# A change to a kernel

A Trainium2 kernel in Tile. Each change is traced through the code before it is run; then its result is given, and at the end why.

## The inputs

From the reference program:

~~~python
D_MODEL = 1024
BATCH = 1
SEQ = 512
DEPTH = 2
GRID_W = 64
CTX_LEN = 256
N_EVEN = (DEPTH + 1) // 2
N_ODD = DEPTH // 2
N_SUB = 3
D_FF = 2816
HEAD_DIM = 64
NA_HEADS = 12
NA_WIN_ROWS = 8
NA_WIN_COLS = 16
NA_QCOL_BLOCK = 16
NA_KCOL_BLOCK = 32
NA_W = NA_HEADS * HEAD_DIM
FNET_GROUPS = 4
FNET_GROUP_DIM = 64
FNET_W = FNET_GROUPS * FNET_GROUP_DIM
IN_EVEN = 3 * NA_W + FNET_W
MIX_EVEN = NA_W + FNET_W
GQA_Q_HEADS = 8
GQA_KV_HEADS = 2
GQA_Q_W = GQA_Q_HEADS * HEAD_DIM
GQA_KV_W = GQA_KV_HEADS * HEAD_DIM
SGU_GROUPS = 4
SGU_CHUNK = 128
SGU_GROUP_DIM = 128
SGU_W = SGU_GROUPS * SGU_GROUP_DIM
IN_ODD = GQA_Q_W + 2 * GQA_KV_W + 2 * SGU_W
MIX_ODD = GQA_Q_W + SGU_W
Q_BLOCK = 128
ROPE_THETA = 10000.0
EPS = 1e-6
NEG_INF = -1e30
kernel_name = "hybrid_natten_fnet_gqa_sgu_macaron_dit"
_drawn_inputs = setup_inputs
def setup_inputs(seed: int = 0) -> dict:
    key = jax.random.key(seed)
    ks = jax.random.split(key, 20)
    D = D_MODEL
    def nrm(k, shape, scale):
        return jax.random.normal(k, shape, jnp.float32) * scale
    return {
        "x": nrm(ks[0], (BATCH, SEQ, D), 1.0),
        "c": nrm(ks[1], (BATCH, D), 1.0),
        "ctx": nrm(ks[2], (BATCH, CTX_LEN, D), 1.0),
        "c_ctx": nrm(ks[3], (D,), 1.0),
        "norm_g": 1.0 + nrm(ks[4], (DEPTH, N_SUB, D), 0.02),
        "w_mod": nrm(ks[5], (DEPTH, D, N_SUB * 3 * D), 0.5 * D ** -0.5),
        "b_mod": nrm(ks[6], (DEPTH, N_SUB * 3 * D), 0.02),
        "ffn_w_gu": nrm(ks[7], (DEPTH, 2, D, 2 * D_FF), D ** -0.5),
        "ffn_w_down": nrm(ks[8], (DEPTH, 2, D_FF, D), D_FF ** -0.5),
        "w_in_ab": nrm(ks[9], (N_EVEN, D, IN_EVEN), D ** -0.5),
        "w_out_ab": nrm(ks[10], (N_EVEN, MIX_EVEN, D), MIX_EVEN ** -0.5),
        "qk_g_a": 1.0 + nrm(ks[11], (N_EVEN, 2, HEAD_DIM), 0.02),
        "rpb_a": nrm(ks[12], (N_EVEN, NA_HEADS, 2 * NA_WIN_ROWS - 1, 2 * NA_WIN_COLS - 1), 0.05),
        "w_in_cd": nrm(ks[13], (N_ODD, D, IN_ODD), D ** -0.5),
        "w_out_cd": nrm(ks[14], (N_ODD, MIX_ODD, D), MIX_ODD ** -0.5),
        "qk_g_d": 1.0 + nrm(ks[15], (N_ODD, 2, HEAD_DIM), 0.02),
        "v_g_c": 1.0 + nrm(ks[16], (N_ODD, SGU_W), 0.02),
        "w_s_c": nrm(ks[17], (N_ODD, SGU_GROUPS, SGU_CHUNK, SGU_CHUNK), SGU_CHUNK ** -0.5),
        "b_s_c": 1.0 + nrm(ks[18], (N_ODD, SGU_GROUPS, SGU_CHUNK), 0.02),
    }
def setup_inputs(seed=0):
    import zlib
    import numpy as np
    out = dict(_drawn_inputs(seed))
    spreads = {}
    factors = {'ctx': 2.768,
     'norm_g': 6.658,
     'qk_g_a': 8.0,
     'rpb_a': 26.195,
     'qk_g_d': 23.169,
     'v_g_c': 37.985,
     'b_s_c': 40.829}
    for name, (base, spread) in spreads.items():
        noise = np.random.default_rng([zlib.crc32(name.encode()), seed]).standard_normal(out[name].shape)
        drawn = base * np.exp(spread * noise) if base else spread * noise
        out[name] = __import__('jax').numpy.asarray(drawn.astype(out[name].dtype))
    for name, factor in factors.items():
        out[name] = (out[name] * factor).astype(out[name].dtype)
    return out
~~~

## The kernel

This version passes the check below. Parts that the changes do not touch are left out, as marked.

~~~python
import math
from itertools import cycle
from contextlib import ExitStack, contextmanager, nullcontext
import concourse.bass as bass
import concourse.tile as tile
from concourse import mybir
from concourse._compat import with_exitstack
from concourse.masks import make_identity
F32 = mybir.dt.float32
F32R = mybir.dt.float32r
I32 = mybir.dt.int32
BF16 = mybir.dt.bfloat16
# ... lines 13 to 15 left out
PSUM = bass.MemoryType.PSUM
DRAM = bass.MemoryType.DRAM
P = 128
D = 1024
KT = D // P
S = 512
CTX = 256
T = S + CTX
NTT = T // P
CHUNKS = ((4, 3, 3, 3, 3, 2, 2, 2), (3, 3, 3, 3, 3, 3, 2, 2))
NACT = 3
NSLOT = 6
NWM = 2
LC = (0, 1)
NDIRECT = (5, 3, 3, 3)
HD = 64
EPS = 1e-6
NA = 768
KEY0 = (0, 64, 192, 256)
LAT = (0, S)
CT = (S, CTX)
LA, LB = (0, 256), (256, 256)
@with_exitstack
def hybrid_backbone_kernel(ctx: ExitStack, tc: tile.TileContext, A: dict, out: bass.AP, stop=None):
    nc = tc.nc
    V, ACT, PE, POOL = nc.vector, nc.scalar, nc.tensor, nc.gpsimd
    const = ctx.enter_context(tc.tile_pool(name="const", bufs=1))
    big = ctx.enter_context(tc.tile_pool(name="big", bufs=1))
# ... lines 44 to 59 stand in the diff
    POOL.memset(ones, 1.0)
    ng = const.tile([P, 6, KT], F32, name="ng")
    bmod = const.tile([P, 2, 72], F32, name="bmod")
    mod = const.tile([P, 2, 2, 72], F32, name="mod")
    gsc = const.tile([P, 2, 6, KT], F32, name="gsc")
    hgt = const.tile([P, 2, 6, KT], F32, name="hgt")
    hh = big.tile([P, KT, T], F32R, tag="hh", name="hh")
    hl = big.tile([P, KT, T], F32R, tag="hl", name="hl")
    st = {"x": big.tile([P, KT, T], F32, tag="x", name="x")}
    def load_constants(pool, l, shape):
        name = ("ab", "cd")[l]
        g = pool.tile([P, 2], F32, name="gq")
        nc.sync.dma_start(g, A["gqk_" + name])
        V.tensor_scalar(g[:, 0:1], g[:, 0:1], HD ** -0.5, None, ALU.mult)
        res = [g]
        for a, sh in (("sel_", [P] + shape), ("bsel_", [32 + shape[1], shape[0], P])):
            o = pool.tile(sh, F32R, name=a + name)
            nc.gpsimd.dma_start(o, A[a + name])
            res.append(o)
        return res
# ... lines 80 to 85 stand in the diff
                try:
                    next(pending[0])
                except StopIteration:
                    pending.pop(0)
    def drain():
        while pending:
            pump()
    def load_silc(tiles, d0, n):
        for v, t in enumerate(tiles):
            nc.sync.dma_start(t, A["cb"][:, v, d0:d0 + n])
            ACT.activation(t, t, AF.Silu)
        return tiles
    def mod_row(w, junk, silc, vecs, outs, behind=()):
        for v in vecs:
            if v == 1:
                POOL.tensor_tensor(w, w, silc[v], op=ALU.mult)
                ACT.activation(w, w, AF.Copy, accum_out=outs[v])
                continue
            with issue_after(behind):
                V.tensor_tensor_reduce(junk, w, silc[v], 1.0, 0.0, ALU.mult, ALU.add, outs[v])
    def mod_finish(l, s, kind, vecs, k0=0, k1=8):
        m0 = s * 24 + kind * 8
        for v in vecs:
            md = mod[:, l, v, m0 + k0:m0 + k1]
            V.tensor_tensor(md, md, bmod[:, l, m0 + k0:m0 + k1], op=ALU.add)
            if kind == 1:
# ... lines 112 to 125 stand in the diff
            for n, (l, s, kind, vecs) in enumerate(items):
# ... lines 127 to 139 stand in the diff
                            for v in vecs:
                                md = mod[:, l, v, m - 7:m + 1]
                                V.tensor_tensor(md, md, state["part"][:, v], op=ALU.add)
                            mod_finish(l, s, kind, vecs)
                    jobs.append(job)
        return jobs
    def sqrt_table():
        d = sm.tile([P, 1], F32, tag="warm", name="warm")
        tc.keep_in_program_order(ACT.activation(d, ones[:, 0:1], AF.Sqrt))
    def rsqrt_sqrt(y, v, pool, shape, tag):
        t = pool.tile(shape, F32, tag=tag, name=tag)
        ACT.activation(y, v, AF.Sqrt)
        V.reciprocal(y, y)
        V.tensor_tensor(t, y, y, op=ALU.mult)
        V.tensor_tensor(t, t, v, op=ALU.mult)
        V.tensor_scalar(t, t, -0.5, 1.5, ALU.mult, ALU.add)
        V.tensor_tensor(y, y, t, op=ALU.mult)
# ... lines 157 to 159 left out
        for _ in range(3):
# ... lines 161 to 163 left out
    class Norm:
        def __init__(self, c0, n, l, s, eng=POOL, room=None):
            self.c0, self.n, self.l, self.s, self.eng = c0, n, l, s, eng
            self.room = room or (lambda: sm.tile([P, 512], F32, tag="t2", name="t2"))
            self.acc = sm.tile([P, 512], F32, tag="nacc", name="nacc", bufs=2)
        def add(self, kt):
            xs = st["x"][:, kt, self.c0:self.c0 + self.n]
            if kt == 0:
                ACT.activation(self.acc[:, :self.n], xs, AF.Square)
            else:
                sq = self.room()
                ACT.activation(sq[:, :self.n], xs, AF.Square)
# ... lines 176 to 184 stand in the diff
            rsqrt_sqrt(y[:, :nt], ms[:, :nt], sm, [P, nt], "rt")
            self.dg = sm.tile([P, 512], F32, tag="t2", name="t2")
# ... lines 187 to 194 stand in the diff
            t = sm.tile([P, 512], F32, tag="t2", name="t2")
            V.scalar_tensor_tensor(t[:, :n], st["x"][:, kt, c0:c0 + n], gsc[:, v, l * 3 + s, kt:kt + 1], self.rb[:, :n], ALU.mult, ALU.mult)
            sh = mod[:, l, v, s * 24 + kt:s * 24 + kt + 1]
            hi = hh[:, kt, c0:c0 + n]
            ACT.activation(hi, t[:, :n], AF.Identity, bias=sh)
            V.scalar_tensor_tensor(hl[:, kt, c0:c0 + n], t[:, :n], sh, hi, ALU.add, ALU.subtract)
        def steps(self, w0=1, w1=2):
            for _ in range(w0):
                yield
            self.sums()
            for _ in range(w1):
                yield
            self.spread()
            for kt in range(KT):
                self.tile(kt)
    def wsplit(pool, r, bufs, tag="w"):
        n = r.shape[-1]
        h = pool.tile([P, n], F32R, tag=tag + "h", name="wh", bufs=bufs)
        lo = pool.tile([P, n], F32R, tag=tag + "l", name="wl", bufs=bufs)
        ACT.copy(h, r)
        V.tensor_tensor(lo, r, h, op=ALU.subtract)
        return h, lo
    def wload(src, n=2048, parts=2):
        r = wraw.tile([P, 2048], F32, tag="wr", name="wr")
        nc.sync.dma_start(r[:, :n], src)
        return [r[:, i * n // parts:(i + 1) * n // parts] for i in range(parts)]
    def by_k(w, k=KT):
        h, lo = (a.rearrange("p (k c) -> p k c", k=k) for a in w)
        return [(h[:, i], lo[:, i]) for i in range(k)]
    def mm3(o, wh, wl, rh, rl, start, stop, again=False):
        PE.matmul(o, wh, rh, start=start, stop=False, skip_group_check=again)
        PE.matmul(o, wh, rl, start=False, stop=False, skip_group_check=again)
        return PE.matmul(o, wl, rh, start=False, stop=stop, skip_group_check=again)
    def issue_after(ins):
        return tc.issue_after(ins[0].ins) if ins else nullcontext()
    def mmh(o, w, kt, cs, c0, n, start, stop):
        mm3(o, w[kt][0][:, cs], w[kt][1][:, cs], hh[:, kt, c0:c0 + n], hl[:, kt, c0:c0 + n], start, stop)
# ... lines 232 to 238 stand in the diff
        n_all = T if with_ctx else S
        nh = n_all // 2
# ... lines 241 to 273 stand in the diff
                return [tuple(a.rearrange("p (k c) -> p k c", k=4)[:, i] for a in w) for i in range(4)]
            def lead_k(w):
                return [tuple(tuple(a[:, (kt % 2) * 256 + j * P:(kt % 2) * 256 + j * P + P] for a in w[kt // 2]) for j in range(2)) for kt in range(KT)]
            def act_tiles():
                return [fp.tile([P, T], F32R, tag="a" + q, name="a" + q, bufs=NACT) for q in "hl"]
            def finish(act, sg, q):
                ACT.copy(act[0][:, q], sg[:, q])
                V.tensor_tensor(act[1][:, q], sg[:, q], act[0][:, q], op=ALU.subtract)
            def activate(act, c0, g, u):
                n = g.shape[-1]
                sg = sg_tile()
                ACT.activation(sg[:, :n], g, AF.Silu)
                V.tensor_tensor(sg[:, :n], sg[:, :n], u, op=ALU.mult)
                ACT.copy(act[0][:, c0:c0 + n], sg[:, :n])
                V.tensor_tensor(act[1][:, c0:c0 + n], sg[:, :n], act[0][:, c0:c0 + n], op=ALU.subtract)
            def mmg(o, w, kt, c0, n, start, stop):
                mm3(o, w[0], w[1], hh[:, kt, c0:c0 + n], hl[:, kt, c0:c0 + n], start, stop)
            def gate_up(n):
                if n == S:
                    return [bank(), bank()]
                b = bank()
                return [b[:, :CTX], b[:, CTX:]]
            def gu(ft):
# ... lines 297 to 303 stand in the diff
                for c0, n in (LAT, CT) if with_ctx else (LAT,):
                    b = gate_up(n)
                    for j in range(2):
                        for kt in range(KT):
# ... lines 308 to 311 left out
            def lead(ws, each=None):
                acts = acts0
                for c0, n in (LAT, CT) if opening else (CT, LAT) if with_ctx else (LA, LB):
                    if n == S:
                        drain()
                    bs = [gate_up(n) for _ in ws]
                    for kt in range(KT):
                        if each is not None and n == S:
                            each(kt)
                        for w, b in zip(ws, bs):
                            for j in range(2):
                                mmg(b[j], w[kt][j], kt, c0, n, kt == 0 and (j == 0 or n == S), kt == KT - 1 and (j == 1 or n == S))
                        pump()
                    for act, b in zip(acts, bs):
                        activate(act, c0, *b)
                drain()
                return acts
            tblk = []
            pe_last, dve_last = [], []
            def combos():
                def tmp(tag):
                    return sm.tile([P, 512], F32, tag=tag, name="tsum", bufs=2)[:, :nh]
                def done(i, k, t):
                    ACT.copy(tblk[i][0][:, k], t)
                    V.tensor_tensor(tblk[i][1][:, k], t, tblk[i][0][:, k], op=ALU.subtract)
                def sums(e, o, first, *terms):
                    op = ALU.subtract
# ... lines 339 to 346 stand in the diff
                for k in range(4):
                    (b11, b12), (b21, b22) = bl[k]
                    a = tmp("nacc")
                    sums(V, a, b12, b11)
                    done(0, k, a)
                    b = tmp("t2")
                    sums(POOL, b, b22, b12)
                    done(2, k, b)
                for k in range(4):
                    (b11, b12), (b21, b22) = bl[k]
                    b = tmp("t2")
                    sums(V, b, b22, [x[:, k] for x in t1])
                    done(1, k, b)
                    a = tmp("nacc")
                    POOL.tensor_tensor(a, b21[0], b, op=ALU.subtract)
                    POOL.tensor_tensor(a, a, b21[1], op=ALU.add)
                    done(3, k, a)
            def gu_w(ft):
                a11, a21, a12, a22 = wload(A["wgs"][fi, ft - 3], 2048, 4)
                w11 = put(a11)
                f3 = s3_tile()
                POOL.tensor_tensor(f3, a11, a21, op=ALU.subtract)
                POOL.tensor_tensor(a21, a21, a22, op=ALU.add)
                s1 = put(a21)
                POOL.tensor_tensor(a11, a21, a11, op=ALU.subtract)
                s2 = put(a11)
                w12 = put(a12)
                POOL.tensor_tensor(a12, a12, a11, op=ALU.subtract)
# ... lines 375 to 386 left out
                sg = sg_tile()
# ... lines 388 to 399 left out
                dve_last[:] = [V.tensor_tensor(sg[:, H2], oc, u2, op=ALU.add)]
                ACT.activation(sg[:, H2], sg[:, H2], AF.Silu)
                product(od, s3, *tblk[2])
                dve_last[:] = [V.tensor_tensor(u2, od, u2, op=ALU.add)]
                V.tensor_tensor(x5, x5, u2, op=ALU.add)
                V.tensor_tensor(sg[:, H2], sg[:, H2], x5, op=ALU.mult)
                act = act_tiles()
                finish(act, sg, H2)
                product(oe, w22, *tblk[3])
                V.tensor_tensor(u2, oe, u2, op=ALU.add)
# ... lines 410 to 438 stand in the diff
            ft = 3
            state = {}
            def some_jobs(n):
                for _ in range(n):
                    if jobs:
                        jobs.pop(0)(fp, state, dve_last)
            rate = len(jobs) / (7 * (20 - ndirect) + 16 * (len(CHUNKS[fi > 0]) - 1))
# ... lines 446 to 451 left out
            for ci, nf in enumerate(CHUNKS[fi > 0]):
                while len(queue) < nf:
                    queue.append((gu if ft < ndirect else gu_w)(ft))
# ... lines 455 to 457 left out
                acts, queue = queue[:nf], queue[nf:]
                last = ci == len(CHUNKS[fi > 0]) - 1
                norms = {}
                if last:
# ... lines 462 to 476 stand in the diff
                    if norms:
                        nm = norms[vec_index(c0)]
                        nm.add(dt)
                        if dt == KT - 1:
                            pending.append(nm.steps(1, 3) if c0 == 0 else nm.steps(1, 3))
                    elif last:
                        nc.sync.dma_start(out[:, dt], st["x"][:, dt, :S])
                ws = []
                order = [(b, q) for b in range(KT) for q in (LAT, CT)]
                if last:
                    order = [(b, q) for q in (CT, LAT) for b in range(KT)]
                for b, q in order:
                    if q is CT and not with_ctx:
                        continue
                    if b == len(ws):
                        for r in wload(A["wdn%d_%d" % (min(fi, 1), ci)][max(fi - 1, 0), b // 4], 512 * nf, 4 if nf > 2 else 2):
# ... lines 493 to 498 stand in the diff
        junk = tiles[2][:, D:].bitcast(BF16)
        nc.sync.dma_start(ng, A["ng"])
        nc.sync.dma_start(bmod, A["bmod"])
        nl = Norm(*LAT, 0, 0, V)
        for kt in range(KT):
            nc.sync.dma_start(x[:, kt, :S], A["xT"][:, kt, :S])
            nl.add(kt)
        silc = load_silc([t[:, :D] for t in tiles[2:]], 0, D)
# ... lines 507 to 517 left out
            r = wraw.tile([P, 2048], F32, tag="wr", name="wr")
# ... lines 519 to 541 left out
        return lead([lead_k(w) for w in slots], each)
    FULL = slice(0, P)
    def head_rms(ap, q, sel, width, rows, first, last):
        for (c0, w), f, e in zip((LAT, CT), first, last):
# ... lines 546 to 548 left out
            sq = sm.tile([P, 512], F32, tag="nacc", name="nacc", bufs=2)
# ... lines 550 to 556 left out
    def rows_inverse(ap, nrow, nrow_c, e, rows, rr):
        parts = []
        used = 0
        for c0, w, n in ((0, S, nrow), (S, CTX, nrow_c)):
            parts.append((c0, w, n, used, used + n * w // e))
            used += n * w // e
        rs = ap.tile([nrow, T], F32, tag="rows", name="rows", bufs=1)
# ... lines 564 to 566 left out
        for c0, w, n, p0, p1 in parts:
# ... lines 568 to 571 left out
        for c0, w, n, p0, p1 in parts:
# ... lines 573 to 589 left out
    def weave(main, filler, share):
        done = 0.0
        given = 0.0
        alive = True
        for cost in main:
            done += cost
            while alive and given < share * done:
                try:
                    given += next(filler)
                except StopIteration:
# ... lines 600 to 611 stand in the diff
        order = []
        for d in range(KT + lag):
            if d < KT:
                order.append((d, 0))
            if d >= lag:
# ... lines 617 to 649 stand in the diff
                    if n == S:
                        drain()
                    b2 = bank2()
                    outs = [b2[:, :512], b2[:, 512:], bank()]
                    for kt in range(KT):
                        for w, o in zip(blocks, outs):
                            mmh(o[:, :n], w, kt, FULL, c0, n, kt == 0, kt == KT - 1)
                        pump()
# ... lines 658 to 663 stand in the diff
                    for kt in range(KT):
                        mmh(o[:, :n], w, kt, FULL, c0, n, kt == 0, kt == KT - 1)
                    ACT.copy(raws[3][:, c0:c0 + n], o[:, :n])
                for kt in range(KT):
                    nc.sync.dma_start(xd[:, kt], st["x"][:, kt])
                rr = rows_tile(ip, 4, bufs=1)
                def qk_norm(t):
                    rs = qk_raw[t]
                    rows = bank2()
# ... lines 673 to 706 left out
                for b in range(3):
                    b2 = bank2()
                    banks = [b2[:, :512], b2[:, 512:], bank()]
                    for hf, r in enumerate(wload(A["wv_ab"][b])):
                        w = split(r, 4)
                        for i in range(NTT):
                            o = banks[i // 2][:, (i % 2) * 256:(i % 2) * 256 + 256]
                            ts = slice(i * P, i * P + P)
# ... lines 715 to 724 left out
                drain()
# ... lines 726 to 729 left out
                def fourier():
                    cs_h, cs_l = wsplit(ip, wload(A["dft_c"], 256, 1)[0], 1, tag="dft")
                    fw = wload(A["wf_ab"])
                    for g in range(2):
# ... lines 734 to 745 left out
                        for i0 in (0, 3):
                            po = bank2()
                            for j in range(3):
                                ts = slice((i0 + j) * P, (i0 + j + 1) * P)
# ... lines 750 to 754 left out
                        pf = bank2()
                        for b, r in enumerate(wload(A["dft_l"][0]) + wload(A["dft_l"][1])):
                            m = split(r, 2)
                            for k in range(2):
                                i = (b % 2) * 2 + k
                                part = slice((b // 2) * P, (b // 2) * P + P)
# ... lines 761 to 763 left out
                        for q in range(4):
                            part = slice((q // 2) * P, (q // 2) * P + P)
# ... lines 766 to 774 left out
                fill = filler()
                def attention():
# ... lines 777 to 783 left out
                    def stage_s(u):
# ... lines 785 to 790 left out
                            bias = ip.tile([P, 4, 256], F32, tag="bias", name="bias", bufs=1)
# ... lines 792 to 796 left out
                        ps = bank()
# ... lines 798 to 816 left out
                    def stage_t(u):
                        ps = bank()
# ... lines 819 to 822 left out
                    def stage_p(u):
# ... lines 824 to 829 left out
                        po = keep[t, a][1]
# ... lines 831 to 845 left out
                    def stage_o(t):
                        al, ac = keep.pop(t)
                        ps = bank2()
# ... lines 849 to 854 left out
                    for i in range(nu + 2):
# ... lines 856 to 861 left out
                        if i >= 2:
                            stage_p(units[i - 2])
                            if late:
                                stage_o(late.pop())
                            if units[i - 2][1:] == (1, 4):
                                late.append(units[i - 2][0])
                        yield 0.85
                        if 1 <= i <= nu:
                            stage_t(units[i - 1])
                        yield 0.85
                    stage_o(late.pop())
                weave(attention(), fill, 0.85)
            xn = big.tile([P, KT, T], F32, tag="x", name="xn")
# ... lines 875 to 896 stand in the diff
                    b2 = bank2()
                    outs = [b2[:, :512], b2[:, 512:]] + [bank()] * (nb - 2)
                    for kt in range(KT):
# ... lines 900 to 908 stand in the diff
                for i in range(3):
                    w = split(qw[1] if i == 0 else qw[i - 1])
                    if i == 0:
                        qw = wload(A["wqkv_cd"][1])
                    o = bank()
                    for kt in range(KT):
                        mmh(o, w, kt, FULL, 0, S, kt == 0, kt == KT - 1)
                    ACT.copy(raws[3 + i], o)
                    head_rms(ip, raws[3 + i], sel[:, 2 + i], S, rows, (False, False), (i == 2, False))
                val = ip.tile([P, NTT, P], F32, name="val")
# ... lines 919 to 932 left out
                    rr = rows_tile(ip, 10, tag="raw", bufs=2)
# ... lines 934 to 963 left out
                def sgu(g, tails):
# ... lines 965 to 973 left out
                    ws = split(rs)
# ... lines 975 to 983 left out
                def sgu_tail(g, sv, u):
# ... lines 985 to 1000 left out
                    po = bank()
# ... lines 1002 to 1019 left out
                def attention():
# ... lines 1021 to 1043 left out
                    def stage_t(u):
                        s, b = keep[u]
                        ps = bank()
# ... lines 1047 to 1052 left out
                    def stage_p(u):
# ... lines 1054 to 1058 left out
                        sums, po = keep[t, a]
# ... lines 1060 to 1065 left out
                    def stage_o(t):
                        ps = bank()
# ... lines 1068 to 1072 left out
                    for i in range(nu + 2):
# ... lines 1074 to 1085 left out
                        yield 1.28
                    stage_o(late.pop())
                pending.append(qk_norm())
                tails = []
                for _ in sgu_all((0, 1), tails):
                    pump()
                drain()
                def filler():
                    yield from sgu_all((2, 3), tails)
                    while tails:
# ... lines 1096 to 1123 stand in the diff
        return np.ascontiguousarray(a)
    def lat(a):
        return a.reshape(8, 8, 8, -1).transpose(1, 0, 2, 3).reshape(512, -1)
    def blocks(w, n):
        k, m = w.shape
        return c(w.reshape(k // 128, 128, m // n, n).transpose(2, 1, 0, 3).reshape(m // n, 128, -1))
    def pairs(b):
        m, p, n = b.shape
# ... lines 1132 to 1146 left out
        for k, nf in enumerate(chunks):
# ... lines 1148 to 1165 left out
    bias = np.empty((12, 128, 3, 256), np.float32)
# ... lines 1167 to 1183 left out
    cs = np.zeros((128, 256))
# ... lines 1185 to 1230 left out
def kernel(stop=None, **inputs):
# ... lines 1232 to 1246 left out
~~~

## The check

Each version is built for the chip and then run in the instruction-level simulator with its race detector on. The run must end, and the outputs must be finite and agree with the reference within bounds. A version can fail by a data race, a semaphore race, a deadlock, NaN or inf, wrong values, a read of memory that it has not written, or a refusal by the build. The simulator fills memory that was never written with NaN and refuses most reads of bytes that still belong to an earlier tile. Tile gives a tile its slot at its first write; tiles of one tag take their slots in the order in which the code first writes them, while other ready work may be reordered; a deadlock over slots is found when the kernel is built.

## Change 1, to the kernel above

~~~diff
--- before.py
+++ after.py
@@ -44,16 +44,25 @@
     sm = ctx.enter_context(tc.tile_pool(name="sm", bufs=2))
     wraw = ctx.enter_context(tc.tile_pool(name="wraw", bufs=2))
     dram = ctx.enter_context(tc.tile_pool(name="dram", bufs=1, space=DRAM))
-    psum = {}
-    @contextmanager
-    def psum_pool(name, singles):
-        with tc.tile_pool(name=name, bufs=1, space=PSUM, reuse_waits="tile") as psum["pool"]:
-            psum["n"] = singles
-            yield
-    def bank():
-        return psum["pool"].tile([P, 512], F32, tag="ps", name="ps", bufs=psum["n"])
+    def opened(name, **kw):
+        es = ExitStack()
+        return es.enter_context(tc.tile_pool(name=name, bufs=1, reuse_waits="tile", **kw)), es.close
+    psum = {"a": ctx.enter_context(tc.tile_pool(name="psa", bufs=1, space=PSUM)), "n": 0}
+    def set_psum(name, kind):
+        if psum.get("kind") != kind:
+            if "close" in psum:
+                psum["close"]()
+            psum["kind"] = kind
+            psum["b"], psum["close"] = opened(name, space=PSUM)
+    def bank(part=None):
+        if part is None:
+            psum["n"] += 1
+            part = psum["n"] % 2
+        if psum["kind"] == "single" and part:
+            return psum["b"].tile([P, 512], F32, tag="pb", name="pb", bufs=4)
+        return psum["a"].tile([P, 512], F32, tag="ps", name="ps", bufs=4)
     def bank2():
-        return psum["pool"].tile([P, 1024], F32, tag="pb", name="pb", bufs=(8 - psum["n"]) // 2)
+        return psum["b"].tile([P, 1024], F32, tag="pp", name="pp", bufs=2)
     ident = const.tile([P, P], F32, name="ident")
     make_identity(nc, ident)
     ones = const.tile([P, P], F32, name="ones")
@@ -80,6 +89,7 @@
     def vec_index(col0):
         return 1 if col0 >= S else 0
     pending = []
+    down_last = []
     def pump(n=1):
         for _ in range(n):
             if pending:
@@ -112,14 +122,6 @@
                 V.scalar_tensor_tensor(gsc[:, v, l * 3 + s, k0:k1], md, 1.0, ng[:, l * 3 + s, k0:k1], ALU.add, ALU.mult)
             if kind == 2:
                 V.tensor_scalar(hgt[:, v, l * 3 + s, k0:k1], md, 0.5 if s != 1 else 1.0, None, ALU.mult)
-    def job_tiles(fp, kind=None):
-        if kind is None:
-            return [job_tiles(fp, k) for k in range(3)]
-        if kind == 0:
-            return [fp.tile([P, 512], F32, tag="silc%d" % v, name="silc", bufs=1) for v in range(2)]
-        if kind == 1:
-            return fp.tile([P, 512], F32, tag="wm", name="wm", bufs=NWM)
-        return fp.tile([P, 512], BF16, tag="junk", name="junk", bufs=1)
     def mod_jobs(items):
         jobs = []
         for hf in range(2):
@@ -127,13 +129,14 @@
                 for kt in range(8):
                     def job(fp, state, behind, l=l, s=s, kind=kind, vecs=vecs, kt=kt, hf=hf, n=n):
                         if n == 0 and kt == 0:
-                            state["silc"] = load_silc(job_tiles(fp, 0), hf * 512, 512)
+                            tiles = [fp.tile([P, 512], F32, tag="silc%d" % v, name="silc", bufs=1) for v in range(2)]
+                            state["silc"] = load_silc(tiles, hf * 512, 512)
                         if kt == 0 and hf == 1:
                             state["part"] = sm.tile([P, 2, 8], F32, tag="mpart", name="mpart")
                         m = s * 24 + kind * 8 + kt
-                        w = job_tiles(fp, 1)
+                        w = fp.tile([P, 512], F32, tag="wm", name="wm", bufs=NWM)
                         nc.sync.dma_start(w, A["wmod"][l, m, :, hf * 512:hf * 512 + 512])
-                        junk = job_tiles(fp, 2)
+                        junk = fp.tile([P, 512], BF16, tag="junk", name="junk", bufs=1)
                         outs = [state["part"][:, v, kt:kt + 1] if hf else mod[:, l, v, m:m + 1] for v in range(2)]
                         mod_row(w, junk, state["silc"], vecs, outs, behind)
                         if kt == 7 and hf:
@@ -176,9 +179,10 @@
                 self.eng.tensor_tensor(self.acc[:, :self.n], self.acc[:, :self.n], sq[:, :self.n], op=ALU.add)
         def sums(self):
             nt = self.n // P
-            ps = bank()
-            for i in range(nt):
-                PE.matmul(ps[:, i:i + 1], self.acc[:, i * P:(i + 1) * P], ones[:, 0:1], start=True, stop=True)
+            ps = bank(vec_index(self.c0))
+            with issue_after(down_last):
+                for i in range(nt):
+                    PE.matmul(ps[:, i:i + 1], self.acc[:, i * P:(i + 1) * P], ones[:, 0:1], start=True, stop=True)
             ms = sm.tile([P, 4], F32, tag="ms", name="ms")
             V.tensor_scalar(ms[:, :nt], ps[:, :nt], 1.0 / D, EPS, ALU.mult, ALU.add)
             y = sm.tile([P, 4], F32, tag="ry", name="ry")
@@ -187,8 +191,9 @@
             V.tensor_tensor(self.dg[:, :self.n].rearrange("p (a b) -> p a b", a=nt), ident[:, None, :].broadcast_to([P, nt, P]),
                             y[:, :nt, None].broadcast_to([P, nt, P]), op=ALU.mult)
         def spread(self):
-            self.rb = bank()
-            PE.matmul(self.rb[:, :self.n], ones, self.dg[:, :self.n], start=True, stop=True)
+            self.rb = bank(vec_index(self.c0))
+            with issue_after(down_last):
+                PE.matmul(self.rb[:, :self.n], ones, self.dg[:, :self.n], start=True, stop=True)
         def tile(self, kt):
             c0, n, l, s = self.c0, self.n, self.l, self.s
             v = vec_index(c0)
@@ -232,7 +237,37 @@
     def residual(ps_ap, dt, c0, n, l, s):
         xs = st["x"][:, dt, c0:c0 + n]
         return V.scalar_tensor_tensor(xs, ps_ap, hgt[:, vec_index(c0), l * 3 + s, dt:dt + 1], xs, ALU.mult, ALU.add)
-    def ffn(l, f, with_ctx, jobs=(), next_sub=None, opening=False):
+    def fill(w, src, eng=V):
+        h, lo = w
+        n = src.shape[-1]
+        ACT.copy(h[:, :n], src)
+        eng.tensor_tensor(lo[:, :n], src, h[:, :n], op=ALU.subtract)
+        return w
+    LEAD = V
+    def lead_ffn(fi):
+        lp, close = opened("lead%d" % fi, side="right")
+        ws = [[tuple(lp.tile([P, 512], F32R, name="lead" + q) for q in "hl") for _ in range(4)] for _ in range(3)]
+        def load():
+            for i in range(3):
+                for w, a in zip(ws[i], wload(A["wgl"][fi, i], 2048, 4)):
+                    fill(w, a, LEAD)
+                yield
+        return ws, close, load()
+    def lead_mixer(src, name):
+        lp, close = opened(name, side="right")
+        ws = [[lp.tile([P, 1024], F32R, name="lead" + q) for q in "hl"] for _ in src]
+        def load():
+            r = None
+            for w, (a, i) in zip(ws, src):
+                if i == 0:
+                    r = wload(a, 1024 * (a.shape[-1] // 1024), a.shape[-1] // 1024)
+                fill(w, r[i], LEAD)
+                if i == 1 or len(r) == 1:
+                    yield
+            rest.extend(r[src[-1][1] + 1:])
+        rest = []
+        return [by_k(w) for w in ws], close, load(), rest
+    def ffn(l, f, with_ctx, jobs=(), next_sub=None, opening=False, lead_in=None, lead_out=None):
         s = 0 if f == 0 else 2
         fi = l * 2 + f
         jobs = list(jobs)
@@ -241,33 +276,27 @@
         H1, H2 = slice(0, nh), slice(nh, n_all)
         TOP, BOT = slice(0, 4), slice(4, 8)
         nslot = NSLOT if jobs else 8
-        with psum_pool(f"pf{fi}", 8), tc.tile_pool(name=f"ffn{fi}", bufs=1, reuse_waits="tile") as fp:
+        set_psum(f"pf{fi}", "single")
+        pool_t = []
+        with tc.tile_pool(name=f"ffn{fi}", bufs=1, reuse_waits="tile") as fp:
             def slot():
                 return (fp.tile([P, 512], F32R, tag="wh", name="wh", bufs=nslot), fp.tile([P, 512], F32R, tag="wl", name="wl", bufs=nslot))
+            def open_t():
+                pool_t[:] = opened("t%d" % fi, side="right")
+            def tt(dt=F32R):
+                return pool_t[0].tile([P, 4 * nh], dt, tag="tt", name="tt", bufs=8)
+            def lead_slots():
+                ws = [slot() for _ in range(nslot)]
+                parts = []
+                for _ in range(4):
+                    t = tt()
+                    parts += [t[:, i * 512:(i + 1) * 512] for i in range(3)]
+                ws += [(parts[2 * i], parts[2 * i + 1]) for i in range(12 - nslot)]
+                return [ws[4 * i:4 * i + 4] for i in range(3)]
             def sg_tile():
                 return fp.tile([P, T], F32, tag="sg", name="sg", bufs=1)
             def s3_tile():
                 return fp.tile([P, 512], F32, tag="s3", name="s3", bufs=1)
-            per = 4 * nh // 512
-            nta = -(-2 * (12 - nslot) // per)
-            def ta():
-                return fp.tile([P, 4 * nh], F32R, tag="ta", name="ta", bufs=nta)
-            def tb(dt=F32R):
-                return fp.tile([P, 4 * nh], dt, tag="tb", name="tb", bufs=8 - nta)
-            def lead_slots():
-                ws = [slot() for _ in range(nslot)]
-                parts = []
-                for i in range(nta):
-                    t = early.pop() if i == 0 and len(early) > 1 else ta()
-                    parts += [t[:, i * 512:(i + 1) * 512] for i in range(per)]
-                ws += [(parts[2 * i], parts[2 * i + 1]) for i in range(12 - nslot)]
-                return [ws[4 * i:4 * i + 4] for i in range(3)]
-            def fill(w, src, eng=V):
-                h, lo = w
-                n = src.shape[-1]
-                ACT.copy(h[:, :n], src)
-                eng.tensor_tensor(lo[:, :n], src, h[:, :n], op=ALU.subtract)
-                return w
             def put(src):
                 return fill(slot(), src)
             def k4(w):
@@ -297,7 +326,7 @@
                 g0, u0, g1, u1 = (k4(put(a)) for a in wload(A["wgs"][fi, ft - 3], 2048, 4))
                 w = list(zip(g0 + g1, u0 + u1))
                 if opening and ft == 3:
-                    t = tb()
+                    t = tt()
                     act = [t[:, :T], t[:, T:]]
                 else:
                     act = act_tiles()
@@ -339,8 +368,7 @@
                     e.tensor_tensor(o, first[0], terms[0][0], op=op)
                     e.tensor_tensor(o, o, terms[0][1], op=op)
                     e.tensor_tensor(o, o, first[1], op=ALU.add)
-                ts = early + [tb() for _ in range(8 - nta - len(early))] + [ta() for _ in range(nta)]
-                ts = [t.rearrange("p (k c) -> p k c", k=4) for t in ts]
+                ts = [tt().rearrange("p (k c) -> p k c", k=4) for _ in range(8)]
                 t1, t3, t2, t4 = (ts[2 * i:2 * i + 2] for i in range(4))
                 tblk.extend((t1, t2, t3, t4))
                 bl = [[[(hh[:, kt, q], hl[:, kt, q]) for q in (H1, H2)] for kt in (k, k + 4)] for k in range(4)]
@@ -410,29 +438,17 @@
                 V.tensor_tensor(sg[:, H1], sg[:, H1], u2, op=ALU.mult)
                 finish(act, sg, H1)
                 return act
-            rows = [tb(F32) for _ in range(4)] if opening else None
-            early = []
             if opening:
+                open_t()
+                rows = [tt(F32) for _ in range(4)]
                 ws = lead_slots()
                 acts0 = [act_tiles() for _ in range(3)]
+                queue = start_up(rows, ws, lead_k, fill, lead)
             else:
                 acts0 = [act_tiles() for _ in range(3)]
-                sg_tile()
-                if jobs:
-                    job_tiles(fp)
-                s3_tile()
-                if not jobs:
-                    early.append(tb())
-                    early.append(ta())
-                ws = lead_slots()
-            if opening:
-                queue = start_up(rows, ws, lead_k, fill, lead)
-            else:
-                for i in range(3):
-                    r = wload(A["wgl"][fi, i], 2048, 4)
-                    for w, a in zip(ws[i], r):
-                        fill(w, a)
-                queue = lead([lead_k(w) for w in ws])
+                queue = lead([lead_k(w) for w in lead_in[0]])
+                lead_in[1]()
+                open_t()
             ndirect = NDIRECT[fi]
             if ndirect == 3:
                 combos()
@@ -462,15 +478,16 @@
                     some_jobs(len(jobs))
                 if last and next_sub is not None:
                     sqrt_table()
-                    sq = [tb(F32) for _ in range(2)]
-                    sq = cycle([t[:, i * 512:(i + 1) * 512] for t in sq for i in range(3)])
+                    sq = cycle([sg_tile()[:, :512], s3_tile()])
                     norms = {0: Norm(*LAT, *next_sub, room=lambda: next(sq)), 1: Norm(*CT, *next_sub, room=lambda: next(sq))}
+                    pool_t[1]()
+                    lead_next = lead_out()
                 def down(dt, w, c0, n):
                     po = bank()
                     for i in range(nf):
                         cs = slice(i * P, i * P + P)
                         with issue_after(pe_last if i == 0 else ()):
-                            mm3(po[:, :n], w[0][:, cs], w[1][:, cs], acts[i][0][:, c0:c0 + n], acts[i][1][:, c0:c0 + n], i == 0, i == nf - 1)
+                            down_last[:] = [mm3(po[:, :n], w[0][:, cs], w[1][:, cs], acts[i][0][:, c0:c0 + n], acts[i][1][:, c0:c0 + n], i == 0, i == nf - 1)]
                     dve_last[:] = [residual(po[:, :n], dt, c0, n, l, s)]
                     pump()
                     tick()
@@ -493,6 +510,14 @@
                             w = put(r)
                             ws += [w] if nf > 2 else [[a[:, i * 256:(i + 1) * 256] for a in w] for i in range(2)]
                     down(b, ws[b], *q)
+                    if norms and q is CT and b >= 4:
+                        next(lead_next[2], None)
+            if not norms:
+                pool_t[1]()
+                return None
+            for _ in lead_next[2]:
+                pass
+        return lead_next
     def start_up(tiles, slots, lead_k, fill, lead):
         x = st["x"]
         rows = [t[:, :D] for t in tiles[:2]]
@@ -600,12 +625,15 @@
                     alive = False
         for _ in filler:
             pass
-    def out_proj(att, wname, l, with_ctx, next_sub):
+    def out_proj(att, wname, l, with_ctx, next_sub, close, fi):
         n = T if with_ctx else S
         korder = (6, 7, 0, 1, 2, 3, 4, 5) if with_ctx else (4, 5, 6, 7, 0, 1, 2, 3)
         for k in korder:
             ACT.copy(hh[:, k, :n], att[k][:, :n])
             V.tensor_tensor(hl[:, k, :n], att[k][:, :n], hh[:, k, :n], op=ALU.subtract)
+        close()
+        set_psum("po%d" % l, "single")
+        ws, close_lead, load = lead_ffn(fi)
         streams = (CT, LAT) if with_ctx else (LA, LB)
         norms = [Norm(*q, *next_sub) for q in streams]
         lag = 3
@@ -617,33 +645,39 @@
                 order.append((d - lag, 1))
         sqrt_table()
         with tc.tile_pool(name="outp%d" % l, bufs=1, reuse_waits="tile") as op:
-            ws = []
+            blocks = []
             for d, q in order:
                 c0, n = streams[q]
                 if q == 0 and d % 2 == 0:
-                    ws += [by_k(wsplit(op, r, 5)) for r in wload(A[wname][d // 2])]
+                    blocks += [by_k(wsplit(op, r, 5)) for r in wload(A[wname][d // 2])]
                 po = bank()
                 for i, k in enumerate(korder):
-                    mmh(po[:, :n], ws[d], k, FULL, c0, n, i == 0, i == KT - 1)
+                    mmh(po[:, :n], blocks[d], k, FULL, c0, n, i == 0, i == KT - 1)
                 residual(po[:, :n], d, c0, n, l, 1)
                 pump()
                 norms[q].add(d)
                 if d == KT - 1:
                     pending.append(norms[q].steps(1, 1) if q == 0 else norms[q].steps(1, 2))
-    def mixer_even():
+                if q == 0 and d >= 6 or q == 1 and d == 4:
+                    next(load)
+            for _ in load:
+                pass
+        return ws, close_lead
+    def mixer_even(lead_in):
         xd = dram.tile([P, KT, T], F32, name="xd")
-        with psum_pool("pm0", 4), tc.tile_pool(name="mix0", bufs=1, side="right", reuse_waits="tile") as mp:
+        if True:
             att = [None] * KT
+            mix = []
             def k3(dt):
-                return mp.tile([P, T], dt, tag="k3", name="k3", bufs=15)
-            with tc.tile_pool(name="in0", bufs=1, reuse_waits="tile") as ip:
+                return mix[0].tile([P, T], dt, tag="k3", name="k3", bufs=15)
+            ip, close_in = opened("in0")
+            if True:
                 gqs, sel, bsel = load_constants(ip, 0, [2, 4])
                 def split(r, k=KT):
                     return by_k(wsplit(ip, r, 3), k)
                 def raw():
                     return ip.tile([P, T], F32, tag="qraw", name="qraw", bufs=4)
-                blocks = [split(r) for r in wload(A["wqk_ab"][0])]
-                blocks.append(split(wload(A["wqk_ab"][1][:, :1024], 1024, 1)[0]))
+                blocks = lead_in[0]
                 raws = [raw() for _ in range(4)]
                 qk_raw = {0: raws[:2], 1: raws[2:]}
                 for c0, n in (CT, LAT):
@@ -658,6 +692,8 @@
                     for q, o in zip(raws, outs):
                         ACT.copy(q[:, c0:c0 + n], o[:, :n])
                 drain()
+                lead_in[1]()
+                mix[:] = opened("mix0", side="right")
                 w = split(wload(A["wqk_ab"][1][:, 1024:], 1024, 1)[0])
                 for c0, n in (LAT, CT):
                     o = bank()
@@ -875,22 +911,26 @@
             for kt in range(KT):
                 nc.sync.dma_start(xn[:, kt], xd[:, kt])
             st["x"] = xn
-            out_proj(att, "wout_ab", 0, True, (0, 2))
-    def mixer_odd():
-        with psum_pool("pm1", 4), tc.tile_pool(name="mix1", bufs=1, side="right", reuse_waits="tile") as mp:
+            def close():
+                close_in()
+                mix[1]()
+            return out_proj(att, "wout_ab", 0, True, (0, 2), close, 1)
+    def mixer_odd(lead_in):
+        if True:
             att = [None] * KT
+            mix = []
             def k2(dt):
-                return mp.tile([P, S], dt, tag="k2", name="k2", bufs=16)
-            with tc.tile_pool(name="in1", bufs=1, reuse_waits="tile") as ip:
+                return mix[0].tile([P, S], dt, tag="k2", name="k2", bufs=16)
+            ip, close_in = opened("in1")
+            if True:
                 gqs, sel, bsel = load_constants(ip, 1, [5, 10])
                 rot = ip.tile([P, P], F32R, name="rot")
                 nc.gpsimd.dma_start(rot, A["rot"])
                 def split(r, k=KT):
                     return by_k(wsplit(ip, r, 3), k)
-                blocks = [split(r) for r in wload(A["wqkv_cd"][2])]
-                qw = wload(A["wqkv_cd"][0])
-                blocks.append(split(qw[0]))
-                raws = [ip.tile([P, T], F32, tag="raw", name="raw", bufs=2) for _ in range(2)] + [k2(F32) for _ in range(4)]
+                blocks = lead_in[0]
+                qw = [None] + lead_in[3]
+                raws = [ip.tile([P, T], F32, tag="raw", name="raw", bufs=2) for _ in range(2)]
                 for c0, n, nb in (CT + (2,), LAT + (3,)):
                     if n == S:
                         drain()
@@ -900,9 +940,13 @@
                         for w, o in zip(blocks, outs):
                             mmh(o[:, :n], w, kt, FULL, c0, n, kt == 0, kt == KT - 1)
                         pump()
+                    if n == S:
+                        drain()
+                        lead_in[1]()
+                        mix[:] = opened("mix1", side="right")
+                        raws += [k2(F32) for _ in range(4)]
                     for q, o in zip(raws, outs):
                         ACT.copy(q[:, c0:c0 + n], o[:, :n])
-                drain()
                 rows = bank2()
                 head_rms(ip, raws[0], sel[:, 0], T, rows, (True, True), (False, True))
                 head_rms(ip, raws[2], sel[:, 1], S, rows, (False, False), (False, False))
@@ -1096,28 +1140,48 @@
                         step(tails)
                         yield 0.5
                 weave(attention(), filler(), 0.25)
-            out_proj(att, "wout_cd", 1, False, (1, 2))
+            def close():
+                close_in()
+                mix[1]()
+            return out_proj(att, "wout_cd", 1, False, (1, 2), close, 3)
+    def closing(w=None):
+        if w:
+            w[1]()
+        if "close" in psum:
+            psum["close"]()
     def dump(w):
         drain()
         for kt in range(KT):
             nc.sync.dma_start(out[:, kt, :w], st["x"][:, kt, :w])
-    ffn(0, 0, True, mod_jobs([(0, s, k, LC) for s in (1, 2) for k in (1, 0, 2)]), (0, 1), opening=True)
+    def lead_even():
+        set_psum("pm0", "pairs")
+        return lead_mixer([(A["wqk_ab"][0], 0), (A["wqk_ab"][0], 1), (A["wqk_ab"][1][:, :1024], 0)], "leadm0")
+    def lead_odd():
+        set_psum("pm1", "pairs")
+        return lead_mixer([(A["wqkv_cd"][2], 0), (A["wqkv_cd"][2], 1), (A["wqkv_cd"][0], 0)], "leadm1")
+    w = ffn(0, 0, True, mod_jobs([(0, s, k, LC) for s in (1, 2) for k in (1, 0, 2)]), (0, 1), opening=True, lead_out=lead_even)
     if stop == "ffn0":
-        return dump(T)
-    mixer_even()
+        dump(T)
+        return closing(w)
+    w = mixer_even(w)
     if stop == "mix0":
-        return dump(T)
-    ffn(0, 1, True, mod_jobs([(1, 0, k, LC) for k in (1, 0, 2)] + [(1, 1, k, LC) for k in (1, 0)] + [(1, 1, 2, (0,))]
-                             + [(1, 2, k, (0,)) for k in (1, 0, 2)]), (1, 0))
+        dump(T)
+        return closing(w)
+    w = ffn(0, 1, True, mod_jobs([(1, 0, k, LC) for k in (1, 0, 2)] + [(1, 1, k, LC) for k in (1, 0)] + [(1, 1, 2, (0,))]
+                                 + [(1, 2, k, (0,)) for k in (1, 0, 2)]), (1, 0), lead_in=w, lead_out=lambda: lead_ffn(2))
     if stop == "ffn1":
-        return dump(T)
-    ffn(1, 0, True, (), (1, 1))
+        dump(T)
+        return closing(w)
+    w = ffn(1, 0, True, (), (1, 1), lead_in=w, lead_out=lead_odd)
     if stop == "ffn2":
-        return dump(T)
-    mixer_odd()
+        dump(T)
+        return closing(w)
+    w = mixer_odd(w)
     if stop == "mix1":
-        return dump(S)
-    ffn(1, 1, False)
+        dump(S)
+        return closing(w)
+    ffn(1, 1, False, lead_in=w)
+    closing()
 def _layout(i):
     import numpy as np
     def c(a):
~~~

### Trace

1. The hunks, in order.
- H1: `psum_pool` goes. Permanent PSUM pool "psa" (tag ps, 4 banks), and a second pool `psum["b"]` that `set_psum` swaps between "single" (tag pb, 4 banks) and "pairs" (tag pp, 2 x 2 banks). `opened` returns a pool and its close.
- H2: new list `down_last`.
- H3, H4: `job_tiles` inlined; tags, shapes and bufs the same.
- H5, H6: `sums` and `spread` take `bank(vec_index(self.c0))`, matmuls behind `down_last`.
- H7: `fill` hoisted; `lead_ffn`, `lead_mixer` open right-side pools for the next phase's first weights.
- H8 to H11: tags ta/tb become tt (bufs 8) in right-side pool "t<fi>"; a non-opening `ffn` uses `lead_in`.
- H12 to H14: `room` cycles over one sg and one s3 tile; the t pool closes and `lead_out()` runs in the last chunk; loads are pumped after CT blocks 4 to 7.
- H15, H16: `out_proj` closes the mixer pools, switches PSUM, loads the next lead.
- H17 to H20: mixers use `lead_in`, and open "mix0"/"mix1" later.
- H21: top-level wiring, `closing`.

2. PSUM space. psa holds 4 x 2 KiB; pb 4 x 2 KiB or pp 2 x 4 KiB. The total is 16 KiB, the 8 banks per partition that the Trainium skill's page "PSUM — Partial Sum Buffer" gives. `bank2()` is called in the mixers only after `lead_even` or `lead_odd` set "pairs".

3. Slots in `lead`, kind "single". With n == S, `bs` takes six banks, alternating: three pb, three ps. In ffn 2 (lead from `lead_ffn(2)`), CT comes first with three banks: two of one tag, one of the other. The pending norms add `bank(1)` tiles in pb and `bank(0)` tiles in ps. The worst case for ps in ffn 2's CT pass: LAT `rb` plus two CT gate banks, three of four, then LAT `sums` already released. In ffn 2 `drain()` precedes the six-bank pass, so `rb` readers are all traced before it. No tile waits for a slot whose release follows it.

4. The switch to "pairs" in the last chunk of ffn 0. `set_psum("pm0", "pairs")` closes pf0. Is a pb tile still used afterwards? `acts` are SBUF tiles, and the gate banks were read by `activate` or `gu_w` before `if last:`. `Norm.__init__` takes no bank. From there `bank()` returns ps only: `po` of each `down`, CT `ps`, CT `rb`. Order is CT b0..7, then LAT b0..7. CT steps are appended at dt 7; pumps in LAT b0 (yield), b1 (`sums`, yield), b2, b3, then b4 `spread` and the tiles, if no pump hides in `tick`. `rb` is read by the eight `tile` calls traced at once, so at most `po`, `rb` and the next `po` are live, three of four.

5. LAT norm across the phase boundary. It is appended at the last `down` and pumped in `mixer_even` during CT: `outs` holds one pp tile and one ps bank; `sums` and `rb` take ps. Three ps at most. Its tiles live in `sm` and psa, both permanent, so the close of `fp` takes nothing from it. `issue_after(down_last)` points to an earlier PE instruction, so by itself it forms no cycle.

6. `room`. `sq = cycle([sg_tile()[:, :512], s3_tile()])`: both tags have bufs 1. Earlier sg and s3 tiles belong to `gu_w` calls; in the last chunk (nf 2) the `while len(queue) < nf` loop is done before `if last:`. First writes occur in `add(1)` and `add(2)`, each `Square` written before the add reads `sq[:, :self.n]`. Lines 446 to 451 (`tick`) are left out; with all 22 tiles (4+3·4+2·3) consumed no further `gu_w` exists to ask for the slot.

7. Right-side order. ffn 0: t0 opens, closes at `pool_t[1]()`, leadm0 opens. Mixer: leadm0 closes, mix0 opens, closes in `close()`, lead1 opens, closes after `lead`, t1 opens. Each close precedes the next open. On the left, outp0 opens after `close_in()`. `tblk` is last read in `gu_w`, and jobs use `fp` and `sm`, so nothing touches t after its close.

8. tt count in the opening. nh = 384, tile 1536 columns. Four `rows`, four lead tiles; `parts` has 12 entries, `12 - nslot` = 6 pairs use all 12, and every tile is written. `gu` at ft 3 asks a ninth tt after `lead` has released them; `combos` later asks eight (NDIRECT[0] = 5, call site left out) while the ft 3 act tile lives until chunk 0's downs, nf 4, which precede ft 5. For ffn 3, nh = 256, `lead_slots` with `range(3)` is not called.

9. Tags in the lead pools. `lp.tile([P, 512], F32R, name="lead" + q)` passes no tag, in a pool with bufs=1. `lead_ffn` makes 12 tiles named "leadh" and 12 "leadl"; `lead_mixer` makes three of each. Do equal names share one slot? If so, in `lead_mixer` block 1's `ACT.copy` needs block 0's release, which needs the kt 7 LAT matmul on block 0, traced after the kt 0 matmul on block 1: a cycle. The default tag comes from the variable name. The passing code gives evidence: `wsplit` and `slot` always pass a tag, and `o = pool.tile(sh, F32R, name=a + name)` in `load_constants` has both tiles live under variable `o`, bufs=1, with differing names. So either the name is the tag, or named untagged tiles never share. Under loop sharing by default, the name is the tag, and "leadh" tiles share a single slot.

10. Following it. In ffn 0's last chunk, after CT b4, `next(lead_next[2])` writes ws[0] h/l, then ws[1] h in the same step (yield only at i == 1). ws[1] h waits for release of ws[0] h. That release depends on all accessors, including `mmh(o[:, :n], w, 7, ...)` on `blocks[0]` for LAT, which reads `hh` from the LAT norm. That norm needs `nm.add(7)` and LAT downs, which can proceed. The scheduler may reorder ready work, so block 0 could run CT and LAT matmuls entirely, then block 1. The obstacle: outs for block 1 CT is `b2[:, 512:]`, held; LAT takes the second pp slot; both fit. ps: CT `bank()` is first written by block 2, and tiles of one tag are first written in code order. LAT `sums` `ps` tile is written after it in code (pump follows kt 0, second pump runs `sums`). So `sums` waits for block 2's first matmul, which needs leadh slot after blocks 0 and 1 release, which need LAT `hh`, which needs `sums`. The cycle closes.

11. The wr tag adds to it: the load's `wr` tile stays until ws[1] is filled, and the next lead load takes the second of two slots until ws[2] is filled. `wload` for wdn b == 4 precedes these, so the downs finish; the later `wload` only waits.

12. Remaining places. `out_proj` calls `next(load)` at (6,0), (7,0), (4,1): three calls for three yields, no StopIteration. In `mixer_odd`, `rest` holds `r[1]`, filled at exhaustion, so `qw[1]` exists; CT copies zip two raws, LAT has six raws against three outs. `fill` operands are SBUF on ACT and V.

13. Weighing. PSUM counts, pool order and generators close. The one fault is the untagged, same-named lead tiles in bufs=1 pools: three (and twelve) simultaneously needed tiles on one slot, with the cycle of step 10, independent of schedule. It rests on the name serving as tag; an SBUF total cannot be formed. The forecast is a slot deadlock found at build.

Verdict before the run: it deadlocks (chance of passing: 17 in 100).

### Result

The version deadlocked.

~~~text
DeadlockException: Deadlock detected!
Tile wr_6181 (needed by I-6182, InstDMACopy from kernel.py::224) is waiting for a slot of tag 'wr' (without tag= or offset=, a tile's tag is its name) of pool 'wraw' (bufs=2); all of that tag's slots are held by wr_5788, wr_5804.
Tile leadh_5715 (needed by I-5792, InstTensorCopy from kernel.py::243) is waiting for a slot of tag 'leadh' (without tag= or offset=, a tile's tag is its name) of pool 'leadm0' (bufs=1); all of that tag's slots are held by leadh_5713.
Tile bias_7058 (needed by I-7060, InstDMACopy from kernel.py::829) is waiting for a slot of tag 'bias' (without tag= or offset=, a tile's tag is its name) of pool 'in0' (bufs=1); all of that tag's slots are held by bias_6878.
If the tiles on a line above must be live at the same time, raise bufs= for their tag or give some of them another tag.
  line 1303, in kernel: with tile.TileContext(nc, schedule_with_timeline_sim=True) as tc:
~~~

## Trying a fix

Steps 9 and 10 found it: pool leadm0 has bufs=1, so leadh_5715 waits for the slot of leadh_5713. The wr_6181 and bias_7058 lines likely follow from that stall. lead_mixer needs three slots per tag; lead_ffn has the same slip and needs twelve.

~~~diff
--- before.py
+++ after.py
@@ -247,5 +247,5 @@
     def lead_ffn(fi):
         lp, close = opened("lead%d" % fi, side="right")
-        ws = [[tuple(lp.tile([P, 512], F32R, name="lead" + q) for q in "hl") for _ in range(4)] for _ in range(3)]
+        ws = [[tuple(lp.tile([P, 512], F32R, tag="lead" + q, name="lead" + q, bufs=12) for q in "hl") for _ in range(4)] for _ in range(3)]
         def load():
             for i in range(3):
@@ -256,5 +256,5 @@
     def lead_mixer(src, name):
         lp, close = opened(name, side="right")
-        ws = [[lp.tile([P, 1024], F32R, name="lead" + q) for q in "hl"] for _ in src]
+        ws = [[lp.tile([P, 1024], F32R, tag="lead" + q, name="lead" + q, bufs=len(src)) for q in "hl"] for _ in src]
         def load():
             r = None
~~~

Every lead tile gets a slot of its own, so no fill waits for a matmul on another block. The pools grow to 24 KiB per partition in lead_mixer and 48 KiB in lead_ffn. The latter equals eight tt tiles at nh = 384, and beside outp's 40 KiB it likely fits. The remaining risk is a second slot cycle or a race in the later phases, which this deadlock kept from running. Chance of passing: 70 in 100.

The patched version passed the check.

The run confirms that one slot per lead tile removes the deadlock, that the larger pools fit and that the check finds no second fault behind it. The patched version was not run on a chip. The patch cures the fault for the check and adds no order; it spends SBUF and gives up none of the change. No run tested the `lead_ffn` edit alone; that it was needed is inferred from its twelve tiles of one name on one slot.

## Why change 1 failed

The rule that decides the case stands in the message: without `tag=` or `offset=`, a tile's tag is its name. All lead tiles of one name in a pool opened by `opened`, with its `bufs=1`, therefore share one slot.

Before the change, `wsplit(ip, r, 3)` gave the mixers' first blocks an explicit tag with three slots, and the `ffn` lead weights came from `slot` and `ta`, each with a tag and a count of their own.

On a chip. The build stops while the instructions are being ordered, so no program exists and nothing reaches a chip.

The trace in hindsight. Steps 9 and 10 decided it: same-named untagged tiles in a `bufs=1` pool, with a cycle through "ps" that holds against the printed code. Step 11 bears on the wr line of the message.

False: step 1's "H21: top-level wiring"; the diff has 19 hunks, and the numbering drifts from the range H12 to H14. Step 9's "The default tag comes from the variable name"; the message says that the tag is the tile's name, which the step inferred in the end. Step 10's "yield only at i == 1"; `len(r) == 1` also yields, for the third block of `lead_even`. Step 6's "Earlier sg and s3 tiles belong to `gu_w` calls"; `activate`, which `lead` calls, also takes an sg tile.

Step 9's cycle by tracing order alone is not yet one, since ready work may be reordered; step 10 supplies the missing link through "ps".

Steps 4, 6 and 8 rested on left-out lines (`tick`, the `combos` call). The patched version passed, so nothing there stood in the way of the check.

To carry over. When a change creates tiles without `tag=` or `offset=`, group those of one pool by name, count how many of each name must be live together, and compare that count with the `bufs` that applies to them.
